# A change to a kernel

A Trainium2 kernel in raw Bass. Each change is traced through the code before it is run; then its result is given, and at the end why.

## The inputs

From the reference program:

~~~python
D_MODEL = 2048
BATCH = 1
SEQ = 512
DEPTH = 1
DEC_BATCH = 8
DEC_SEQ = 8
PAST_LEN = 2048
PAGE_SIZE = 128
N_HEADS = 8
QK_NOPE_DIM = 128
QK_ROPE_DIM = 64
V_HEAD_DIM = 128
Q_RANK = 512
KV_RANK = 256
MLA_WIDTH = N_HEADS * V_HEAD_DIM
MLA_SCALE = (QK_NOPE_DIM + QK_ROPE_DIM) ** -0.5
ROPE_THETA = 10000.0
Q_BLOCK = 128
POOL_GROUPS = 4
POOL_WINDOWS = (2, 4, 8, 16)
POOL_GROUP_DIM = 128
POOL_WIDTH = POOL_GROUPS * POOL_GROUP_DIM
POOL_STATE_LEN = 15
MEM_TOKENS = 256
MEM_HEADS = 4
MEM_HEAD_DIM = 128
MEM_WIDTH = MEM_HEADS * MEM_HEAD_DIM
D_MIX = MLA_WIDTH + POOL_WIDTH + MEM_WIDTH
D_IN = Q_RANK + KV_RANK + QK_ROPE_DIM + POOL_WIDTH + MEM_WIDTH + D_MIX
SPLIT_POINTS = (Q_RANK, Q_RANK + KV_RANK, Q_RANK + KV_RANK + QK_ROPE_DIM,
                Q_RANK + KV_RANK + QK_ROPE_DIM + POOL_WIDTH,
                Q_RANK + KV_RANK + QK_ROPE_DIM + POOL_WIDTH + MEM_WIDTH)
RMS_EPS = 1e-6
kernel_name = "hymba_mla_pool_memory_decode_step"
~~~

The reference program's inputs, by name, type and shape:

~~~text
x_prompt: float32 [1, 512, 2048]
x_sample: float32 [8, 8, 2048]
mem_prompt: float32 [1, 256, 2048]
cache_ckv: float32 [1, 160, 128, 256]
cache_krope: float32 [1, 160, 128, 64]
page_table: int32 [8, 16]
state_pool: float32 [1, 8, 15, 512]
cache_mem_k: float32 [1, 8, 256, 4, 128]
cache_mem_v: float32 [1, 8, 256, 4, 128]
attn_norm: float32 [1, 2048]
mem_norm: float32 [1, 2048]
w_in: float32 [1, 2048, 3904]
q_a_norm: float32 [1, 512]
w_q_b: float32 [1, 512, 8, 192]
kv_a_norm: float32 [1, 256]
w_k_b: float32 [1, 256, 8, 128]
w_v_b: float32 [1, 256, 8, 128]
w_pool: float32 [1, 4, 128, 128]
pool_scale: float32 [1, 512]
w_mem_kv: float32 [1, 2048, 1024]
w_out: float32 [1, 2048, 2048]
final_norm: float32 [2048]
~~~

## The kernel

This version passes the check below. Parts that the changes do not touch are left out, as marked.

~~~python
import math
from contextlib import ExitStack
import numpy as np
import concourse.bass as bass
from concourse import mybir
F32 = mybir.dt.float32
F32R = mybir.dt.float32r
I32 = mybir.dt.int32
ALU = mybir.AluOpType
ACT = mybir.ActivationFunctionType
AX = mybir.AxisListType.X
P = 128
D = 2048
SEQ = 512
DB, DS = 8, 8
NS = DB * DS
T = SEQ + NS
# ... lines 18 to 20 left out
PAST, PAGE = 2048, 128
NPAGE = PAST // PAGE
NH, NOPE, ROPE, DV = 8, 128, 64, 128
QR, KVR = 512, 256
# ... lines 25 to 45 left out
def f32(ap):
    return ap.bitcast(F32)
# ... lines 48 to 66 left out
class Map:
    def __init__(self, nc, start):
        self.nc, self.at = nc, start
    def __call__(self, name, shape, dtype=F32):
        one = place(self.nc, self.at, name, shape, dtype)
        self.at += 4 * math.prod(shape[1:])
        return one
# ... lines 74 to 76 left out
    def sem(self, name):
        one = self.held.enter_context(self.nc.semaphore(name))
        self.used.append(one)
        return one
# ... lines 81 to 84 left out
        for one in self.old_used:
# ... lines 86 to 113 left out
    before = u - (HI if u < FIRST + SPL else SPL)
# ... lines 115 to 122 left out
def split_lo(dve, s, u0, u1, lo=0):
    for u in range(u0, u1):
        dve.wait_ge(s.w_hi, u + 1)
        w = unit_width(u)
        dve.tensor_tensor(s.wlo[:, u % RAW, lo:w], s.wraw[:, u % RAW, lo:w], f32(hi_slot(s, u)[:, lo:w]),
                          ALU.subtract).then_inc(s.w_lo, 1)
# ... lines 129 to 135 left out
def front_stage(nc, a, s):
    with ExitStack() as ctx:
        sem = s.sem
        xraw, xhi, xlo, gx = s.xraw, s.xhi, s.xlo, s.gx
        at = Map(nc, 0)
# ... lines 141 to 150 left out
        at = Map(nc, mem)
# ... lines 152 to 161 left out
        def by_seq(ap):
            return ap[:, UPAD + SEQ:ULEN].rearrange("p (b t) -> p b t", t=UEXT)
# ... lines 164 to 173 left out
        tail, tail_sb, st_in = sem("p_tail"), sem("p_tail_sb"), sem("p_state_in")
# ... lines 175 to 189 left out
        with nc.Block() as block:
            @block.sync
            def _(sp):
# ... lines 193 to 234 left out
                sp.wait_ge(tail_sb, 2)
                sp.dma_start(a["o_pool_p"], xnat[0:STATE, 0, 0:GR * P]).then_inc(out, 16)
                for b in range(DB):
                    sp.dma_start(a["o_pool_s"][b, STATE - DS:STATE, :],
                                 xnat[DS * b:DS * b + DS, 1, 0:GR * P]).then_inc(out, 16)
# ... lines 240 to 246 left out
            def _(pool):
# ... lines 248 to 250 left out
                pool.memset(s.kvn[:, 4, :], 0.0).then_inc(prep, 1)
# ... lines 252 to 263 left out
                pool.tensor_tensor(k1, t[0], t[1], ALU.subtract).then_inc(rope, 1)
                pool.tensor_tensor(k2, t[2], t[3], ALU.add).then_inc(rope, 1)
                pool.wait_ge(st_in, 16)
                pool.memset(U[:, :, 0:UPAD], 0.0).then_inc(prep, 1)
                for g in range(GR):
                    src = s0[:, DB * STATE * g:DB * STATE * (g + 1)].rearrange("p (b t) -> p b t", t=STATE)
                    pool.tensor_copy(by_seq(U[:, g, :])[:, :, 0:STATE], src).then_inc(prep, 1)
                n = 0
                for g in range(GR):
# ... lines 273 to 279 left out
                    for level in range(g + 1):
                        sh = 1 << level
                        lo += sh
                        pool.tensor_tensor(nxt[:, lo:ULEN], cur[:, lo:ULEN], cur[:, lo - sh:ULEN - sh],
                                           ALU.add).then_inc(win, 1)
# ... lines 285 to 296 left out
            def _(act):
# ... lines 298 to 323 left out
                for c, (k0, k1) in enumerate(X_CHUNKS):
                    act.wait_ge(xt_landed[c], 16)
                    for k in range(k0, k1):
# ... lines 327 to 333 left out
                        if k % KV_K == KV_K - 1 or k == KD - 1:
                            act.wait_ge(x_hi, k + 1)
                            part = unit_rows(k // KV_K)
                            act.activation(xs[:, part, 0:NS], f32(xhi[:, part, SEQ:T]), ACT.Copy).then_inc(xs_hi, 1)
# ... lines 338 to 373 left out
                for j in range(GR - 1, FRONT):
                    u = BASE + 2 * j + 2
                    split_hi(act, s, u, u + 2)
                    if j == 7:
                        act.wait_ge(tail, 1)
                        act.activation(xnat[0:STATE, 0, 0:GR * P], k4[0:STATE, 2, :], ACT.Copy).then_inc(tail_sb, 1)
                        act.activation(xnat[0:NS, 1, 0:GR * P], k4[0:NS, 3, :], ACT.Copy).then_inc(tail_sb, 1)
# ... lines 381 to 388 left out
            def _(dve):
# ... lines 390 to 400 left out
                dve.tensor_tensor(s.wlo[:, 0, 0:KV], s.wraw[:, 0, 0:KV], f32(hi_slot(s, 0)[:, 0:KV]), ALU.subtract).then_inc(w0_lo, 1)
                for k in range(KD):
# ... lines 403 to 407 left out
                    dve.scalar_tensor_tensor(out=xlo[:, k, :], in0=xraw[:, k, :], scalar=gx[:, k:k + 1],
                                             in1=f32(xhi[:, k, :]), op0=ALU.mult, op1=ALU.subtract).then_inc(x_lo, 1)
                    if k % KV_K == KV_K - 1 or k == KD - 1:
                        dve.wait_ge(x_lo, k + 1)
                        part = unit_rows(k // KV_K)
                        dve.tensor_copy(xs[:, part, NS:2 * NS], f32(xlo[:, part, SEQ:T])).then_inc(xs_lo, 1)
                def memory(k):
                    dve.wait_ge(m_hi, k + 1)
                    dve.scalar_tensor_tensor(out=mlo[:, k, :], in0=mraw[:, k, :], scalar=gmem[:, k:k + 1],
                                             in1=f32(mhi[:, k, :]), op0=ALU.mult, op1=ALU.subtract).then_inc(m_lo, 1)
                    split_lo(dve, s, mem_unit(k), mem_unit(k) + 1)
                def u_evac(g):
# ... lines 420 to 426 left out
                    dve.tensor_tensor(by_seq(U[:, g, :])[:, :, STATE:UEXT],
                                      acc[:, 1, SEQ - TH:TH].rearrange("p (b t) -> p b t", t=DS),
                                      rbc[:, 1, SEQ - TH:TH].rearrange("p (b t) -> p b t", t=DS), ALU.mult).then_inc(u_ready, 1)
                    dve.tensor_tensor(us[:, g, :], acc[:, 1, SEQ - TH:TH], rbc[:, 1, SEQ - TH:TH], ALU.mult).then_inc(u_ready, 1)
                for i in range(MIXED):
                    memory(2 * i)
                    memory(2 * i + 1)
                    if i == 0:
# ... lines 435 to 437 left out
                        dve.tensor_tensor(s.kvn[0:NS, 4, :], kv_bank(4)[0:NS], th[0:NS, 0:KV], ALU.add).then_inc(kv_raw, 1)
                        for r in range(4):
                            dve.tensor_copy(s.kvn[:, r, :], kv_bank(r)).then_inc(kv_raw, 1)
                    if i == 2:
                        dve.wait_ge(bc, 1)
                        dve.tensor_copy(rbc[:].rearrange("p a b -> p (a b)"), k4[:, 2:4, :].rearrange("p a b -> p (a b)")[:, 0:T]).then_inc(bc_out, 1)
# ... lines 444 to 450 left out
                    if i == 1:
# ... lines 452 to 457 left out
                        for r in range(TT):
                            m = rows(r)
                            dve.tensor_scalar(s.kvn[0:m, r, :], s.kvn[0:m, r, :], rx[0:m, 3, r:r + 1], None, ALU.mult).then_inc(kv_z, 1)
# ... lines 461 to 474 left out
                    if i == 4:
                        dve.wait_ge(wp_hi, 1)
                        dve.tensor_tensor(wpl[:], wpr[:], f32(wph[:]), ALU.subtract).then_inc(wp_lo, 1)
# ... lines 478 to 480 left out
                for j in range(GR - 1, FRONT):
# ... lines 482 to 491 left out
                    if j in QA:
                        dve.tensor_tensor(halves(s.zq[:, QA.index(j), :]), acc, rbc[:], ALU.mult).then_inc(z_out, 1)
# ... lines 494 to 503 left out
                    if 0 <= g < GR:
# ... lines 505 to 510 left out
                        dve.scalar_tensor_tensor(out=wide[:, 0:SEQ], in0=sm[:, UPAD:UPAD + SEQ], scalar=1.0 / GW[g],
                                                 in1=U[:, g, UPAD:UPAD + SEQ], op0=ALU.mult, op1=ALU.subtract).then_inc(chain, 1)
# ... lines 513 to 519 left out
                        dve.tensor_tensor(dlo[:], wide[:, 0:T], f32(dhi[:]), ALU.subtract).then_inc(diff, 1)
# ... lines 521 to 621 left out
PW = 2 * KVR + PAGE
KW = PW - KVR
# ... lines 624 to 626 left out
KEYS = PAST + NS
HEAD_W = 6 * P
DENSE = 4 * (2 * TH + GT * T + T + RAW * SLOT + SPL * SLOT + KD * T + KD)
# ... lines 630 to 634 left out
def middle_stage(nc, a, s):
    with ExitStack() as ctx:
        sem = s.sem
# ... lines 638 to 645 stand in the diff
        mx, st = at("s_max", [P, 8]), at("s_stat", [P, 8])
        kr_raw = at.at
        kraw = at("k_raw", [P, KRING, 4, KW])
        kr = at("kr_hl", [P, 2, 512], F32R)
        kth = at("kt_hi", [P, HRING, 2, 512], F32R)
        v_raw = at.at
# ... lines 652 to 661 stand in the diff
        sq, v, root, r = at("zq_sq", [P, 4, T]), at("qv", [P, T]), at("qroot", [P, T]), at("qr", [P, T])
        rt = place(nc, kr_raw + 2 * 4 * 4 * KW, "rope_tmp", [NS, 4, NH * 32])
# ... lines 664 to 669 stand in the diff
        assert at.at <= v_raw
        s.early = DENSE + kr_raw, DENSE + at.at
        at = Map(nc, kr_raw)
        s.wqr_lo = at("wqr_lo", [P, 4, NH * ROPE], F32R)
        at.at = kr_raw + 8 * NH * ROPE * 4
        s.wvb_lo, s.wqk_lo = at("wvb_lo", [P, 2, NH * DV], F32R), at("wqk_lo", [P, 2, HEAD_W], F32R)
        ps = lambda n, sh: ctx.enter_context(nc.psum_tensor(n, sh, F32))
# ... lines 677 to 682 stand in the diff
        qn_ps, qn_sb, lat_ps, lat_hi, lat_lo = sem("q_qnp"), sem("q_qns"), sem("q_latp"), sem("q_lathi"), sem("q_latlo")
        rope_ps, roped, qrt_ps, qrt_hi, qrt_lo = sem("q_ropep"), sem("q_roped"), sem("q_qrtp"), sem("q_qrthi"), sem("q_qrtlo")
        kt_ps, kt_sb, vs_done = sem("q_ktp"), sem("q_kts"), sem("q_vs")
        s.middle_sums = z[:, (2 * FEATS - 1) % 3, 0:TH]
        half, z_out, bent, gated = sem("f_half"), sem("f_zout"), sem("f_bent"), sem("f_gated")
# ... lines 688 to 694 stand in the diff
        pv, o_low, o_sb, ot_ps, ot_sb = sem("s_pv"), sem("s_olow"), sem("s_osb"), sem("s_otps"), sem("s_otsb")
        def by_seq(ap, par):
            return ap.rearrange("p (h b t) -> p b h t", h=NH, b=DB)[:, par::2, :, :]
# ... lines 698 to 703 stand in the diff
        def keys_t(t, n):
            return t[:, n % KRING, :, 0:KVR].rearrange("p j (c k) -> p j c k", c=2)
        def key_rope(t, n):
            return t[:, n % KRING, :, KVR:KW]
        def gate_slot(j):
            return (j - GATE[0] + GR) % GT
        with nc.Block() as block:
            @block.sync
            def _(sp):
                page = {}
                def load_keys(n):
                    if n >= KRING:
                        sp.wait_ge(sc_ps, n - KRING + 1)
                    for j in range(4):
                        page[n, j] = sp.value_load(pages[0:1, 4 * n + j:4 * n + j + 1], min_val=0, max_val=a["cache"].shape[0] - 1)
                        sp.dma_start(kraw[:, n % KRING, j, :],
                                     a["cache"][bass.ds(page[n, j], 1), :, KVR:PW].rearrange("o p c -> (o p) c")).then_inc(k_in[n % KRING], 16)
                def load_values(m):
                    if m >= VRING:
                        sp.wait_ge(pv, m - VRING + 1)
                    for j in range(4):
                        sp.dma_start(vraw[:, m % VRING, j, :],
                                     a["cache"][bass.ds(page.pop((m, j)), 1), :, 0:KVR].rearrange("o p c -> (o p) c")).then_inc(v_in[m % VRING], 16)
# ... lines 727 to 746 left out
                for i in range(2):
                    sp.dma_start(msk[NS * i:NS * i + NS, :], a["new_mask"]).then_inc(msk_in, 16)
# ... lines 749 to 756 left out
                for n in range(STEPS):
                    if n + KRING < QUADS:
                        load_keys(n + KRING)
# ... lines 760 to 766 stand in the diff
                        sp.wait_ge(sc_ps, QUADS)
                        sp.dma_start(s.wqr[:], a["w_qr"]).then_inc(wqr_in, 16)
                        sp.dma_start(s.wvb[:], a["w_vb"]).then_inc(s.wvb_in, 16)
                        for h in range(2):
                            sp.dma_start(s.wqk[:, h, :], a["w_qk"][h]).then_inc(s.wqk_in[h], 16)
# ... lines 772 to 777 stand in the diff
                    for p in range(p0, p1):
                        if p % 2:
                            u = FIRST + p // 2 + SPL
# ... lines 781 to 794 left out
                def keys_hi(n):
                    act.wait_ge(k_in[n % KRING], 64 * (n // KRING + 1))
                    if n >= 2:
                        act.wait_ge(sc_ps, n - 1)
# ... lines 799 to 805 left out
                def exps(b, part):
                    at = mine(b, 0)
                    e = sc[at, 1024 * part:(1024, KEYS)[part]]
                    act.activation(e, e, ACT.Exp, bias=st[at, 1:2], scale=SCALE, accum_out=st[at, 2 + part:3 + part]).then_inc(exped, 1)
                act.activation(sq[:, 0:3, new], s.zq[:, 0:3, new], ACT.Square).then_inc(squared, 1)
                act.activation(sq[:, 0:3, old], s.zq[:, 0:3, old], ACT.Square).then_inc(squared, 1)
# ... lines 812 to 818 stand in the diff
                act.activation(root[:, old], v[:, old], ACT.Sqrt).then_inc(rooted, 1)
                fill(0, 8)
                act.wait_ge(lat_ps, 1)
# ... lines 822 to 831 stand in the diff
                fill(9, QPARTS)
                for n in range(STEPS):
                    b, q = divmod(n, 4)
                    if n + 1 < QUADS:
                        keys_hi(n + 1)
                    if n < QUADS:
                        act.wait_ge(sc_ps, n + 1)
# ... lines 839 to 847 stand in the diff
                    fill(p0, min(p0 + 1, p1))
                    if n == STEPS - 3:
                        act.wait_ge(wqr_in, 16)
                        act.activation(s.wqr_hi[:], s.wqr[:], ACT.Copy).then_inc(wqr_done, 1)
                    if q == 0 and 2 <= b <= DB + 1:
# ... lines 853 to 855 left out
                        act.activation(ol[:], p_o[NS:2 * NS, 0:KVR], ACT.Copy).then_inc(o_low, 1)
                    if q == 0 and 1 <= b <= DB:
                        act.wait_ge(pa_ps, b)
                        act.activation(pt[:, 0:8, 0:NS], p_p[:].rearrange("p (g r) -> p g r", g=8), ACT.Copy).then_inc(pt_hi, 1)
                    if q == 1 and 1 <= b <= DB:
                        act.wait_ge(pb_ps, b)
# ... lines 862 to 868 stand in the diff
                    m = n - VLAG + 1
                    if 0 <= m < QUADS:
                        values_hi(m)
# ... lines 872 to 877 left out
            def _(dve):
# ... lines 879 to 884 left out
                def tlink(ins):
                    t[0] += 1
                    ins.then_inc(tchain, 1)
                    dve.wait_ge(tchain, t[0])
                def fill_sums(p0, p1):
                    for p in range(p0, p1):
                        j, hf = FRONT + p // 4, p % 2
                        if p % 4 == 1 and p >= 4 and j - 1 in GATE:
# ... lines 893 to 895 left out
                            dve.scalar_tensor_tensor(out=g, in0=th[:], scalar=1.0, in1=g, op0=ALU.add, op1=ALU.mult).then_inc(gated, 1)
# ... lines 897 to 919 left out
                def keys_lo(n):
                    dve.wait_ge(kt_hi, 2 * n + 1)
                    dve.tensor_tensor(kr[ROPE:P, n % 2, :].rearrange("p (j k) -> p j k", j=4), key_rope(kraw, n)[ROPE:P],
                                      f32(kr[ROPE:P, n % 2, :]).rearrange("p (j k) -> p j k", j=4), ALU.subtract).then_inc(kr_lo, 1)
                    dve.wait_ge(kt_hi, 2 * n + 2)
                    dve.tensor_tensor(keys_t(klo, n), keys_t(kraw, n),
                                      f32(kth[:, n % 2, :, :]).rearrange("p c (j k) -> p j c k", j=4), ALU.subtract).then_inc(kt_lo, 1)
                def values_lo(m):
                    dve.wait_ge(v_hi, m + 1)
                    dve.tensor_tensor(vlo[:, m % VRING, :, :], vraw[:, m % VRING, :, :], f32(vh[:, m % HRING, :, :]),
                                      ALU.subtract).then_inc(v_lo, 1)
                dve.wait_ge(s.w_used, FIRST)
# ... lines 932 to 938 stand in the diff
                    dve.wait_ge(pre, 1)
                    dve.tensor_tensor(sq[:, 0, cols], sq[:, 0, cols], sq[:, 1, cols], ALU.add).then_inc(pre, 1)
                dve.wait_ge(summed, 1)
                link(dve.tensor_scalar(v[:, new], p_m[:, 0:NS], 1.0 / QR, EPS, ALU.mult, ALU.add))
# ... lines 943 to 946 left out
                for k in range(4):
                    dve.scalar_tensor_tensor(out=s.zq[:, k, new], in0=s.zq[:, k, new], scalar=gq[:, k:k + 1], in1=r[:, new],
                                             op0=ALU.mult, op1=ALU.mult).then_inc(normed, 1)
                dve.wait_ge(summed, 2)
                dve.tensor_scalar(v[:, old], p_p[:], 1.0 / QR, EPS, ALU.mult, ALU.add).then_inc(varied, 1)
                fill(0, 4)
# ... lines 953 to 959 stand in the diff
                for k in range(4):
                    dve.scalar_tensor_tensor(out=s.zq[:, k, old], in0=s.zq[:, k, old], scalar=gq[:, k:k + 1], in1=r[:, old],
                                             op0=ALU.mult, op1=ALU.mult).then_inc(normed, 1)
                fill(4, 6)
                dve.wait_ge(rope_ps, 1)
                rope_heads(dve, link, p_p[0:NS, :].rearrange("p (h c) -> p h c", h=NH), cs[:], sn[:],
                           [rt[:, j, :].rearrange("p (h c) -> p h c", h=NH) for j in range(4)], qrt[:], NH, roped)
# ... lines 967 to 978 stand in the diff
                dve.wait_ge(msk_in, 32)
                for n_ in range(STEPS):
# ... lines 981 to 983 left out
                    if n_ < QUADS:
# ... lines 985 to 987 left out
                        at = mine(b, 0)
                        dve.tensor_tensor_reduce(out=sc[at, 512 * q:512 * q + 512], in0=p_s[at, n_ % 2, :],
                                                 in1=low[at, :], scale=1.0, scalar=-3.0e38, op0=ALU.add, op1=ALU.max,
                                                 accum_out=mx[at, q:q + 1]).then_inc(sc_sb, 1)
                    if q == 3 and b < DB:
                        dve.wait_ge(sc_sb, n_ + 1)
# ... lines 994 to 1002 stand in the diff
                    p0, p1 = parts_by(n_), parts_by(n_ + 1)
                    if n_:
                        fill_units(min(parts_by(n_ - 1) + 1, p0), p0)
                    fill(p0, min(p0 + 1, p1))
                    if q == 0 and 2 <= b <= DB + 1:
                        dve.wait_ge(o_low, b - 1)
                        dve.wait_ge(inv, b - 1)
                        tlink(dve.tensor_tensor(ol[:], p_o[0:NS, 0:KVR], ol[:], ALU.add))
# ... lines 1011 to 1017 stand in the diff
                        dve.tensor_tensor(pt[:, 0:8, NS:2 * NS], p_p[:].rearrange("p (g r) -> p g r", g=8),
                                          f32(pt[:, 0:8, 0:NS]), ALU.subtract).then_inc(pt_lo, 1)
                    if q == 1 and 2 <= b <= DB + 1:
                        dve.wait_ge(ot_ps, b - 1)
                        for c in range(2):
                            dve.tensor_copy(s.olt[:, c, :, b - 2, :],
                                            p_m[:, NS * (2 + c):NS * (3 + c)].rearrange("p (h t) -> p h t", h=NH)).then_inc(ot_sb, 1)
                    if q == 1 and 1 <= b <= DB:
                        dve.wait_ge(pt_hi, 3 * b - 1)
                        dve.tensor_tensor(pt[:, 8:16, NS:2 * NS], p_p[:].rearrange("p (g r) -> p g r", g=8),
                                          f32(pt[:, 8:16, 0:NS]), ALU.subtract).then_inc(pt_lo, 1)
                        e = mine(b - 1, 0)
                        dve.wait_ge(exped, 2 * b)
                        tlink(dve.tensor_tensor(st[e, 4:5], st[e, 2:3], st[e, 3:4], ALU.add))
# ... lines 1032 to 1035 left out
                    if n_ == STEPS - 2:
                        dve.wait_ge(wqr_done, 1)
                        dve.tensor_tensor(s.wqr_lo[:], s.wqr[:], f32(s.wqr_hi[:]), ALU.subtract).then_inc(wqr_done, 1)
# ... lines 1039 to 1042 left out
                dve.wait_ge(ot_sb, 2 * DB)
            @block.tensor
            def _(pe):
# ... lines 1046 to 1063 left out
                for c in range(2):
                    pe.transpose(p_s[:, 0, NS * c:NS * c + NS], s.kvn[0:NS, 4, P * c:P * c + P], s.ident[0:NS, 0:NS])
                pe.transpose(p_s[0:ROPE, 0, 2 * NS:3 * NS], s.kvn[0:NS, 4, KVR:KV], s.ident[0:NS, 0:NS]).then_inc(kt_ps, 1)
                fill(0, 1)
                pe.wait_ge(pre_new, 2)
                pe.matmul(p_m[:, 0:NS], s.ones[:], sq[:, 0, new], start=True, stop=True).then_inc(summed, 1)
# ... lines 1070 to 1075 left out
                for h in range(NH):
                    for k in range(4):
                        last = pe.matmul(p_o[:, NS * h:NS * h + NS], wqn[:, k, NOPE * h:NOPE * h + NOPE],
                                         s.zq[:, k, SEQ:T], start=k == 0, stop=k == 3)
# ... lines 1080 to 1083 left out
                for k in range(4):
                    last = pe.matmul(p_p[0:NS, :], s.zq[:, k, SEQ:T], wqr[:, k, :], start=k == 0, stop=k == 3)
# ... lines 1086 to 1089 left out
                pe.wait_ge(kt_sb, 2)
                for h in range(NH):
                    for c in range(2):
                        last = pe.matmul(p_s[:, c, NS * h:NS * h + NS], wkt[:, h, P * c:P * c + P],
                                         qn[:, NS * h:NS * h + NS], start=True, stop=True)
                last.then_inc(lat_ps, 1)
                fill(8, 9)
                pe.wait_ge(roped, 4)
                for h in range(NH):
                    last = pe.transpose(p_m[:, NS * h:NS * h + NS], qrt[:, h, :], s.ident[0:NS, 0:NS])
# ... lines 1100 to 1102 left out
                pe.wait_ge(qrt_lo, 2)
                for n in range(STEPS):
                    b, q = divmod(n, 4)
                    p0, p1 = parts_by(n), parts_by(n + 1)
                    if n < QUADS:
# ... lines 1108 to 1112 left out
                        out = p_s[:, n % 2, :]
                        for c in range(2):
                            pe.matmul(out, ql[:, b, c, :], kth[:, n % 2, c, :], start=c == 0, stop=False)
# ... lines 1116 to 1132 stand in the diff
                            last = pe.transpose(p_m[:, NS * (2 + c):NS * (3 + c)], ol[:, P * c:P * c + P], s.ident[0:NS, 0:NS])
                        last.then_inc(ot_ps, 1)
                    if q == 1 and 1 <= b <= DB:
                        pe.wait_ge(pt_lo, 3 * b - 2)
                        for g in range(8):
                            last = pe.transpose(p_p[:, NS * g:NS * g + NS], sc[mine(b - 1, 0), P * (8 + g):P * (9 + g)],
                                                s.ident[mine(b - 1, 0), mine(b - 1, 0)])
                        last.then_inc(pb_ps, 1)
                    m = n - VLAG
                    if 0 <= m < QUADS:
                        if m % 4 == 0:
                            pe.wait_ge(pt_lo, 3 * (m // 4) + 1)
                            if m:
                                pe.wait_ge(o_sb, m // 4)
                        if m % 4 >= 2:
                            pe.wait_ge(pt_lo, 3 * (m // 4) + m % 4)
                        pe.wait_ge(v_lo, m + 1)
                        for j in range(4):
                            g = 4 * (m % 4) + j
# ... lines 1152 to 1164 stand in the diff
                        if b >= 2:
                            pe.wait_ge(pt_lo, 3 * (b - 1))
                        for g in range(8):
                            last = pe.transpose(p_p[:, NS * g:NS * g + NS], sc[mine(b - 1, 0), P * g:P * g + P], s.ident[mine(b - 1, 0), mine(b - 1, 0)])
                        last.then_inc(pa_ps, 1)
                    fill(min(p0 + 1, p1), p1)
def rope_heads(dve, link, q, cos, sin, tmp, out, heads, roped):
# ... lines 1172 to 1177 left out
    for o in (0, ROPE):
        dve.tensor_tensor(out[:, :, o:o + 32], tmp[0], tmp[1], ALU.subtract).then_inc(roped, 1)
        dve.tensor_tensor(out[:, :, o + 32:o + 64], tmp[2], tmp[3], ALU.add).then_inc(roped, 1)
def newton(dve, link, v, t, out):
    link(dve.tensor_tensor(t, out, out, ALU.mult))
    link(dve.tensor_tensor(t, t, v, ALU.mult))
    link(dve.tensor_scalar(t, t, -0.5, 1.5, ALU.mult, ALU.add))
# ... lines 1185 to 1187 left out
QROW = DS + P
# ... lines 1189 to 1206 left out
        at = lambda off, name, shape, dtype=F32R: place(nc, off, name, shape, dtype)
# ... lines 1208 to 1223 left out
def attention_stage(nc, a, s):
    with ExitStack() as ctx:
        sem = s.sem
        W = HEAD_W
        wr, wl = s.wqk, s.wqk_lo
        at = Map(nc, 0)
# ... lines 1230 to 1238 left out
        msk = at("causal", [P, SEQ])
# ... lines 1240 to 1242 left out
        at = Map(nc, s.early[1])
        operands = at.at
        wvh = at("wvb_hi", [P, 2, NH * DV], F32R)
        qrt, tmp = at("qr_tok_p", [P, 2, NH, ROPE]), at("rope_tmp_p", [P, 4, NH * 32])
        pr = at("probs", [P, 2, TRI[4]])
        pth, ptl = at("pt_hi", [P, 11 * P], F32R), at("pt_lo", [P, 11 * P], F32R)
        at = Map(nc, operands)
        qmh, qml = at("qm_hi", [P, MH, SEQ], F32R), s.qm_lo
        kmh, kml = at("km_hi", [P, MH, MT], F32R), at("km_lo", [P, MH, MT], F32R)
        at = Map(nc, s.early[0])
# ... lines 1253 to 1255 left out
        at = Map(nc, 0)
        qp, pp = at("q_pad", [P, 16 * QROW]), at("p_pad", [P, 2, 4 * MROW])
        gp, od = s.gp, s.od
        ps = lambda n, sh: ctx.enter_context(nc.psum_tensor(n, sh, F32))
        p_t, p_s, p_qk, p_o = ps("pa_t", [P, 2, 512]), ps("pa_s", [P, 3, 512]), ps("pa_qk", [P, 2, 512]), ps("pa_o", [P, 512])
# ... lines 1261 to 1269 left out
        sc_ps, nmax, exped, inv, scaled = sem("a_scps"), sem("a_nmax"), sem("a_exp"), sem("a_inv"), sem("a_scaled")
# ... lines 1271 to 1329 left out
        def slot_free(eng, u):
# ... lines 1331 to 1334 left out
            elif u < 2:
                eng.wait_ge(sc_ps, 4 * NH)
# ... lines 1337 to 1352 left out
        with nc.Block() as block:
            @block.sync
            def _(sp):
# ... lines 1356 to 1365 left out
                sp.dma_start(msk[:], a["causal"]).then_inc(msk_in, 16)
# ... lines 1367 to 1381 left out
                sp.wait_ge(sc_ps, 4 * NH)
# ... lines 1383 to 1409 left out
                sp.dma_start(yt.y3[0:NS, 4, :], a["x"][SEQ:T, 512 * 3:D]).then_inc(g_in, 16)
# ... lines 1411 to 1429 left out
            def _(act):
                def latents(k):
                    act.activation(qah[:, k, :], s.zq[:, k, 0:SEQ], ACT.Copy).then_inc(qa_hi, 1)
# ... lines 1433 to 1436 left out
                def rope_high(i):
                    rows = slice(P * i, P * i + P)
                    act.wait_ge(tq_ps, i + 1)
                    act.activation(qst[0:ROPE, 0::2, rows], tq_pairs(0, i), ACT.Copy).then_inc(tq_hi, 1)
                    act.activation(qst[ROPE:P, 1::2, rows], tq_pairs(1, i), ACT.Copy).then_inc(tq_hi, 1)
                    act.activation(qst[0:ROPE, 1::2, rows], tq_pairs(1, i), ACT.Copy).then_inc(tq_hi, 1)
# ... lines 1443 to 1447 left out
                def queries_keys(h, j):
                    act.wait_ge(qk_ps, qk_count(h, j))
                    if h:
                        act.wait_ge(sc_ps, 4 * h)
                    act.activation(qkh[:, j, :], qk_bank(h, j), ACT.Copy).then_inc(qk_hi, 1)
                def exps(h, i):
                    act.wait_ge(nmax, 4 * h + i + 1)
                    act.activation(p_rows(h, i), p_rows(h, i), ACT.Exp, bias=st[:, h % 2, 0, i:i + 1], scale=-1.0,
                                   accum_out=st[:, h % 2, 1, i:i + 1]).then_inc(exped, 1)
# ... lines 1457 to 1522 left out
                def sample_high(k):
# ... lines 1524 to 1528 left out
                    act.activation(yt.ms[:, k, 0:NS], s.mix[:, k, SEQ:T], ACT.Copy).then_inc(y_shi, 1)
# ... lines 1530 to 1547 left out
                act.activation(kst[0:ROPE, :], p_s[0:ROPE, 2, :], ACT.Copy).then_inc(kr_hi, 1)
                act.activation(kst[ROPE:P, :], p_s[0:ROPE, 2, :], ACT.Copy).then_inc(kr_hi, 1)
# ... lines 1550 to 1661 left out
            def _(dve):
                def out_low(u):
# ... lines 1664 to 1666 left out
                    dve.tensor_tensor(lo_[:], yt.raw[:, u % ORAW, :], f32(hi_[:]), ALU.subtract).then_inc(y_lo, 1)
                def mix_low(k):
                    dve.wait_ge(y_mhi, k + 1)
                    mix_free(dve, k)
                    dve.tensor_tensor(yt.ml[k][:], s.mix[:, k, 0:SEQ], f32(yt.mh[k][:]), ALU.subtract).then_inc(y_mlo, 1)
                def sample_low(k):
                    dve.wait_ge(y_shi, k + 1)
                    dve.tensor_tensor(yt.ms[:, k, NS:2 * NS], s.mix[:, k, SEQ:T], f32(yt.ms[:, k, 0:NS]), ALU.subtract).then_inc(y_slo, 1)
# ... lines 1675 to 1679 left out
                def add(b):
# ... lines 1681 to 1683 left out
                    for i in range(TT):
                        v = columns(i, b)
                        dve.tensor_tensor(v, v, y_bank(b, i)[0:y_rows(i), :], ALU.add).then_inc(added, 1)
                    dve.wait_ge(lowd, b + 1)
                    dve.wait_ge(added, 6 * b + 5)
                    dve.tensor_tensor(v, v, yt.low, ALU.add).then_inc(added, 1)
                def latents(k, n):
                    dve.wait_ge(qa_hi, n + 1)
                    dve.tensor_tensor(qal[:, k, 0:SEQ], s.zq[:, k, 0:SEQ], f32(qah[:, k, :]), ALU.subtract).then_inc(qa_lo, 1)
                def rope(i):
# ... lines 1694 to 1706 left out
                    dve.tensor_tensor(qrt[:, i % 2, :, 0:32], t[0], t[1], ALU.subtract).then_inc(roped, 1)
                    dve.wait_ge(q_read, 4 * i + 4)
                    dve.tensor_tensor(qrt[:, i % 2, :, 32:64], t[2], t[3], ALU.add).then_inc(roped, 1)
                def values_low(i):
                    for j in range(2):
                        dve.wait_ge(v_hi, 2 * i + j + 1)
                        dve.tensor_tensor(v_out(vl, i, j), v_bank(i, j), f32(v_out(vh, i, j)), ALU.subtract).then_inc(v_lo, 1)
                def rope_low(i):
                    rows = slice(P * i, P * i + P)
                    dve.wait_ge(tq_hi, 3 * i + 3)
                    dve.tensor_tensor(qst[ROPE:P, 0::2, rows], tq_pairs(0, i), f32(qst[0:ROPE, 0::2, rows]), ALU.subtract).then_inc(tq_lo, 1)
                    dve.tensor_tensor(qst[ROPE:P, 1::2, rows], tq_pairs(1, i), f32(qst[ROPE:P, 1::2, rows]), ALU.subtract).then_inc(tq_lo, 1)
                def weights(h):
                    dve.wait_ge(w_hi, h + 1)
                    dve.tensor_tensor(wl[:, h % 2, :], wr[:, h % 2, :], f32(wh[:, h % 2, :]), ALU.subtract).then_inc(w_lo, 1)
# ... lines 1722 to 1946 left out
            def _(pe):
# ... lines 1948 to 1998 left out
                def scores(h, i):
# ... lines 2000 to 2249 left out
        sem = s.sem
# ... lines 2251 to 2362 left out
~~~

## The check

Each version is built for the chip and then run in the instruction-level simulator with its race detector on. The run must end, and the outputs must be finite and agree with the reference within bounds. A version can fail by a data race, a semaphore race, a deadlock, NaN or inf, wrong values, a read of memory that it has not written, or a refusal by the build. The simulator fills memory that was never written with NaN and refuses most reads of bytes that still belong to an earlier tile. The race detector takes semaphore waits and drains, with what follows from them, as order. Queue order serves between TensorE's matmuls and transposes, except in the row-tile case below; on another engine it does not order a compute instruction's write after an earlier compute instruction's read, whatever the distance. It also counts as data races, when nothing orders them, two engines on one PSUM bank and 32-partition quadrant, reads included; two matmuls from different row tiles of one tiling mode into one bank and quadrant; and two Pool instructions in which different Q7 cores both read or both write the same 16 partitions, the cores being counted from each operand's start partition. A wait on an engine's compute instruction covers its earlier compute instructions. Most reads of SBUF or PSUM bytes last written under another tensor's name are refused, padding included.

## Change 1, to the kernel above

~~~diff
--- before.py
+++ after.py
@@ -638,8 +638,8 @@
         xhi, xlo, rbc, gt, th = s.xhi, s.xlo, s.rbc, s.gt, s.th
         at = Map(nc, 0)
         ql, qrs = at("q_lat", [P, DB, 2, 2 * NS], F32R), at("q_rope", [P, DB, 2 * NS], F32R)
-        ckt_s, krt_s = at("ckt_s", [P, 2 * NS]), at("krt_s", [ROPE, NS])
-        vs_hi, vs_lo = at("vs_hi", [NS, KVR], F32R), at("vs_lo", [NS, KVR], F32R)
+        ckt_s, krt_s = at("ckt_s", [P, 2 * NS]), at("krt_s", [P, NS])
+        vs_hi, vs_lo = at("vs_hi", [P, KVR], F32R), at("vs_lo", [P, KVR], F32R)
         pages = at("pages", [1, DB * NPAGE], I32)
         msk = at("new_mask", [P, 2 * NS - DS])
         gq, cs, sn = at("g_q", [P, 4]), at("cos_s", [NS, 32]), at("sin_s", [NS, 32])
@@ -652,10 +652,10 @@
         vraw = at("v_raw", [P, VRING, 4, KVR])
         vh = at("v_hi", [P, HRING, 4, KVR], F32R)
         low = at("s_low", [P, 512])
-        sc = at("scores", [P, KEYS])
+        sc = at("scores", [P, KEYS + NS])
         pt = at("probs_t", [P, NPAGE + 1, 2 * NS], F32R)
         ol, inv_s = at("o_lat", [NS, KVR]), at("s_inv", [NS, 8])
-        ttmp = at("tail_tmp", [P, NS])
+        tails = s.zq[:, :, SEQ:T]
         klo = place(nc, kr_raw, "k_lo", [P, KRING, 4, KW], F32R)
         vlo = place(nc, v_raw, "v_lo", [P, VRING, 4, KVR], F32R)
         at = Map(nc, kr_raw + 2 * 4 * 4 * KW)
@@ -664,6 +664,8 @@
         at = Map(nc, v_raw)
         wqn, wqr, wkt = at("wqn", [P, 4, NH * NOPE]), at("wqr", [P, 4, NH * ROPE]), at("wkt", [P, NH, KVR])
         qn, qrt = at("qn_s", [P, NH * NS]), at("qr_tok", [NS, NH, 2 * ROPE])
+        at = Map(nc, v_raw)
+        qraw, rraw = at("q_raw", [P, 2, DB // 2, 2 * NS]), at("qr_raw", [P, DB // 2, 2 * NS])
         at = Map(nc, kr_raw)
         s.wqr, s.wqr_hi, s.wvb, s.wqk = (at("wqr_p", [P, 4, NH * ROPE]), at("wqr_hi", [P, 4, NH * ROPE], F32R),
                                          at("wvb_p", [P, 2, NH * DV]), at("wqk_raw", [P, 2, HEAD_W]))
@@ -677,6 +679,7 @@
         z, p_s, p_p, p_o, p_m = ps("z3", [P, 3, 512]), ps("ps_s", [P, 2, 512]), ps("ps_p", [P, 512]), ps("ps_o", [P, 512]), ps("ps_m", [P, 512])
         w_in, tab, pg_in, msk_in = [sem(f"q_w{i}") for i in range(3)], sem("q_tab"), sem("q_pages"), sem("s_mask")
         new, old = slice(SEQ, T), slice(0, SEQ)
+        zeros = sem("s_zeros")
         squared, summed, chain, rooted, normed = sem("q_sq"), sem("q_sum"), sem("q_chain"), sem("q_root"), sem("q_norm")
         zq_out = sem("q_zqout")
         varied, pre_new, pre_old = sem("q_var"), sem("q_prenew"), sem("q_preold")
@@ -688,7 +691,7 @@
         k_in, v_in = [sem(f"s_kin{i}") for i in range(KRING)], [sem(f"s_vin{i}") for i in range(VRING)]
         kt_hi, kt_lo, kr_lo, v_hi, v_lo = sem("s_kthi"), sem("s_ktlo"), sem("s_krlo"), sem("s_vhi"), sem("s_vlo")
         sc_ps, sc_low, sc_sb = sem("s_scps"), sem("s_sclow"), sem("s_scsb")
-        tail_ps, tail_low, tail_sb, tchain, exped = sem("s_tailps"), sem("s_taillow"), sem("s_tailsb"), sem("s_chain"), sem("s_exp")
+        tail_ps, tail_out, tail_sb, tchain, exped = sem("s_tailps"), sem("s_tailout"), sem("s_tailsb"), sem("s_chain"), sem("s_exp")
         nmax, inv = sem("s_nmax"), sem("s_inv")
         wqr_in, wqr_done = sem("o_wqrin"), sem("o_wqr")
         pa_ps, pb_ps, pc_ps, pt_hi, pt_lo = sem("s_paps"), sem("s_pbps"), sem("s_pcps"), sem("s_pthi"), sem("s_ptlo")
@@ -698,6 +701,8 @@
         def hl(ap, part, par):
             lo = NS * (part ^ par)
             return ap[:, par::2, lo:lo + NS].rearrange("p b (h t) -> p b h t", h=NH)
+        def pairs(ap, par):
+            return ap[:, :, NS * par:NS * par + NS].rearrange("p j (h t) -> p j h t", h=NH)
         def mine(b, part):
             lo = NS * ((b % 2) ^ part)
             return slice(lo, lo + NS)
@@ -760,7 +765,7 @@
                     m = n - 2
                     if 0 <= m < QUADS:
                         if m == 0:
-                            sp.wait_ge(sc_ps, 1)
+                            sp.wait_ge(tail_ps, 1)
                         load_values(m)
                     refill(parts_by(n), parts_by(n + 1))
                     if n == QUADS:
@@ -772,6 +777,12 @@
             @block.gpsimd
             def _(pool):
                 s.zero_old(pool)
+                pool.memset(krt_s[ROPE:P, :], 0.0).then_inc(zeros, 1)
+                pool.memset(f32(vs_hi[NS:P, :]), 0.0).then_inc(zeros, 1)
+                pool.memset(f32(vs_lo[NS:P, :]), 0.0).then_inc(zeros, 1)
+                pool.wait_ge(zeros, 3)
+                pool.wait_ge(lat_ps, 1)
+                pool.memset(sc[:, KEYS:KEYS + NS], 0.0).then_inc(zeros, 1)
             @block.scalar
             def _(act):
                 def fill_units(p0, p1):
@@ -812,7 +823,7 @@
                 act.wait_ge(zq_out, 1)
                 act.activation(sq[:, 3, new], s.zq[:, 3, new], ACT.Square).then_inc(squared, 1)
                 act.activation(sq[:, 3, old], s.zq[:, 3, old], ACT.Square).then_inc(squared, 1)
-                act.activation(vs_hi[:], s.kvn[0:NS, 4, 0:KVR], ACT.Copy).then_inc(vs_done, 1)
+                act.activation(vs_hi[0:NS, :], s.kvn[0:NS, 4, 0:KVR], ACT.Copy).then_inc(vs_done, 1)
                 act.wait_ge(chain, 1)
                 act.activation(root[:, new], v[:, new], ACT.Sqrt).then_inc(rooted, 1)
                 act.wait_ge(varied, 1)
@@ -822,10 +833,12 @@
                 for c in range(2):
                     for par in range(2):
                         act.activation(hl(ql[:, :, c, :], 0, par), by_seq(p_s[:, c, :], par), ACT.Copy).then_inc(lat_hi, 1)
+                        act.activation(pairs(qraw[:, c, :, :], par), by_seq(p_s[:, c, :], par), ACT.Copy).then_inc(lat_hi, 1)
                 fill(8, 9)
                 act.wait_ge(qrt_ps, 1)
                 for par in range(2):
                     act.activation(hl(qrs[:], 0, par), by_seq(p_m[:], par), ACT.Copy).then_inc(qrt_hi, 1)
+                    act.activation(pairs(rraw[:], par), by_seq(p_m[:], par), ACT.Copy).then_inc(qrt_hi, 1)
                 act.wait_ge(normed, 8)
                 act.wait_ge(roped, 4)
                 keys_hi(0)
@@ -839,9 +852,9 @@
                         if n:
                             act.wait_ge(sc_sb, n)
                         act.activation(low[mine(b, 0), :], p_s[mine(b, 1), n % 2, :], ACT.Copy).then_inc(sc_low, 1)
-                    if q == 0 and b < DB:
-                        act.wait_ge(tail_ps, b + 1)
-                        act.activation(ttmp[mine(b, 0), :], p_m[mine(b, 1), 0:NS], ACT.Copy).then_inc(tail_low, 1)
+                    if n == 0:
+                        act.wait_ge(tail_ps, 1)
+                        act.activation(tails[:], p_m[:, 0:DB // 2 * NS].rearrange("p (j k) -> p j k", k=NS), ACT.Copy).then_inc(tail_out, 1)
                     p0, p1 = parts_by(n), parts_by(n + 1)
                     if n:
                         fill_units(min(parts_by(n - 1) + 1, p0), p0)
@@ -862,7 +875,7 @@
                         act.activation(pt[:, 8:16, 0:NS], p_p[:].rearrange("p (g r) -> p g r", g=8), ACT.Copy).then_inc(pt_hi, 1)
                     if q == 2 and 1 <= b <= DB:
                         act.wait_ge(pc_ps, b)
-                        act.activation(pt[0:NS, 16, 0:NS], p_m[0:NS, NS:2 * NS], ACT.Copy).then_inc(pt_hi, 1)
+                        act.activation(pt[:, 16, 0:NS], p_m[:, NS:2 * NS], ACT.Copy).then_inc(pt_hi, 1)
                     fill_gates(min(p0 + 1, p1), p1)
                     if n == STEPS - 1:
                         fill_units(min(p0 + 1, p1), p1)
@@ -932,7 +945,7 @@
                 dve.tensor_tensor(s.zq[:, 3, :].rearrange("p (a b) -> p a b", a=2), s.front_sums, rbc[:], ALU.mult).then_inc(zq_out, 1)
                 dve.wait_ge(kt_ps, 1)
                 dve.tensor_copy(ckt_s[:], p_s[:, 0, 0:2 * NS]).then_inc(kt_sb, 1)
-                dve.tensor_copy(krt_s[:], p_s[0:ROPE, 0, 2 * NS:3 * NS]).then_inc(kt_sb, 1)
+                dve.tensor_copy(krt_s[0:ROPE, :], p_s[0:ROPE, 0, 2 * NS:3 * NS]).then_inc(kt_sb, 1)
                 for n_, (cols, pre) in enumerate(((new, pre_new), (old, pre_old))):
                     dve.wait_ge(squared, n_ + 3)
                     dve.tensor_tensor(sq[:, 0:2, cols], sq[:, 0:2, cols], sq[:, 2:4, cols], ALU.add).then_inc(pre, 1)
@@ -953,7 +966,7 @@
                 dve.wait_ge(qn_ps, 1)
                 dve.tensor_copy(qn[:], p_o[:]).then_inc(qn_sb, 1)
                 dve.wait_ge(vs_done, 1)
-                dve.tensor_tensor(vs_lo[:], s.kvn[0:NS, 4, 0:KVR], f32(vs_hi[:]), ALU.subtract).then_inc(vs_done, 1)
+                dve.tensor_tensor(vs_lo[0:NS, :], s.kvn[0:NS, 4, 0:KVR], f32(vs_hi[0:NS, :]), ALU.subtract).then_inc(vs_done, 1)
                 dve.wait_ge(rooted, 2)
                 link(dve.reciprocal(r[:, old], root[:, old]))
                 newton(dve, link, v[:, old], root[:, old], r[:, old])
@@ -967,12 +980,12 @@
                 fill(6, 8)
                 for c in range(2):
                     for par in range(2):
-                        dve.wait_ge(lat_hi, 2 * c + 2)
-                        dve.tensor_tensor(hl(ql[:, :, c, :], 1, par), by_seq(p_s[:, c, :], par), f32(hl(ql[:, :, c, :], 0, par)),
+                        dve.wait_ge(lat_hi, 4 * c + 2 * par + 2)
+                        dve.tensor_tensor(hl(ql[:, :, c, :], 1, par), pairs(qraw[:, c, :, :], par), f32(hl(ql[:, :, c, :], 0, par)),
                                           ALU.subtract).then_inc(lat_lo, 1)
                 for par in range(2):
-                    dve.wait_ge(qrt_hi, 2)
-                    dve.tensor_tensor(hl(qrs[:], 1, par), by_seq(p_m[:], par), f32(hl(qrs[:], 0, par)), ALU.subtract).then_inc(qrt_lo, 1)
+                    dve.wait_ge(qrt_hi, 2 * par + 2)
+                    dve.tensor_tensor(hl(qrs[:], 1, par), pairs(rraw[:], par), f32(hl(qrs[:], 0, par)), ALU.subtract).then_inc(qrt_lo, 1)
                 fill(8, 9)
                 keys_lo(0)
                 fill(9, QPARTS)
@@ -994,9 +1007,8 @@
                         tlink(dve.reduce_max(st[at, 0:1], mx[at, 0:5], AX))
                         dve.tensor_scalar(st[at, 1:2], st[at, 0:1], -SCALE, None, ALU.mult).then_inc(nmax, 1)
                     if q == 0 and b < DB:
-                        dve.wait_ge(tail_low, b + 1)
-                        tlink(dve.tensor_tensor(ttmp[at, :], p_m[at, 0:NS], ttmp[at, :], ALU.add))
-                        dve.tensor_tensor_reduce(out=sc[at, PAST:KEYS], in0=ttmp[at, :], in1=msk[at, NS - DS - DS * b:2 * NS - DS - DS * b],
+                        dve.wait_ge(tail_out, 1)
+                        dve.tensor_tensor_reduce(out=sc[at, PAST:KEYS], in0=tails[at, b // 2, :], in1=msk[at, NS - DS - DS * b:2 * NS - DS - DS * b],
                                                  scale=1.0, scalar=-3.0e38, op0=ALU.add, op1=ALU.max,
                                                  accum_out=mx[at, 4:5]).then_inc(tail_sb, 1)
                         dve.wait_ge(tail_sb, b + 1)
@@ -1011,7 +1023,7 @@
                         dve.tensor_scalar(ol[:], ol[:], inv_s[:, b % 2:b % 2 + 1], None, ALU.mult).then_inc(o_sb, 1)
                     if q == 2 and 1 <= b <= DB:
                         dve.wait_ge(pt_hi, 3 * b)
-                        dve.tensor_tensor(pt[0:NS, 16, NS:2 * NS], p_m[0:NS, NS:2 * NS], f32(pt[0:NS, 16, 0:NS]),
+                        dve.tensor_tensor(pt[:, 16, NS:2 * NS], p_m[:, NS:2 * NS], f32(pt[:, 16, 0:NS]),
                                           ALU.subtract).then_inc(pt_lo, 1)
                     if q == 0 and 1 <= b <= DB:
                         dve.wait_ge(pt_hi, 3 * b - 2)
@@ -1116,17 +1128,15 @@
                             pe.matmul(out.rearrange("p (j k) -> p j k", j=4), ql[:, b, c, :],
                                       klo[:, n % KRING, :, P * c:P * c + P], start=False, stop=False)
                         pe.matmul(out, qrs[:, b, :], kr[:, n % 2, :], start=False, stop=True).then_inc(sc_ps, 1)
-                    if q == 0 and b < DB:
-                        if b >= 2:
-                            pe.wait_ge(pt_lo, 3 * (b - 1))
-                        if b >= 3:
-                            pe.wait_ge(ot_sb, 2 * (b - 2))
-                        for c in range(2):
-                            pe.matmul(p_m[:, 0:NS], f32(ql[:, b, c, :]), ckt_s[:, NS * c:NS * c + NS], start=c == 0, stop=False)
-                        pe.matmul(p_m[:, 0:NS], f32(qrs[0:ROPE, b, :]), krt_s[:], start=False, stop=True).then_inc(tail_ps, 1)
+                    if n == 0:
+                        pe.wait_ge(zeros, 1)
+                        for j in range(DB // 2):
+                            out = p_m[:, NS * j:NS * j + NS]
+                            for c in range(2):
+                                pe.matmul(out, qraw[:, c, j, :], ckt_s[:, NS * c:NS * c + NS], start=c == 0, stop=False)
+                            last = pe.matmul(out, rraw[:, j, :], krt_s[:], start=False, stop=True)
+                        last.then_inc(tail_ps, 1)
                     fill(p0, min(p0 + 1, p1))
-                    if q == 1 and 1 <= b < DB:
-                        pe.wait_ge(tail_sb, b + 1)
                     if q == 1 and 2 <= b <= DB + 1:
                         pe.wait_ge(o_sb, b - 1)
                         for c in range(2):
@@ -1152,13 +1162,17 @@
                             pe.matmul(p_o[:, 0:KVR], pt[:, g, :], vh[:, m % HRING, j, :], start=g == 0, stop=False)
                             last = pe.matmul(p_o[:, 0:KVR], pt[:, g, :], vlo[:, m % VRING, j, :], start=False, stop=False)
                         if m % 4 == 3:
-                            pe.matmul(p_o[:, 0:KVR], pt[0:NS, 16, :], vs_hi[:], start=False, stop=False)
-                            last = pe.matmul(p_o[:, 0:KVR], pt[0:NS, 16, :], vs_lo[:], start=False, stop=True)
+                            pe.wait_ge(zeros, 3)
+                            pe.matmul(p_o[:, 0:KVR], pt[:, 16, :], vs_hi[:], start=False, stop=False)
+                            last = pe.matmul(p_o[:, 0:KVR], pt[:, 16, :], vs_lo[:], start=False, stop=True)
                         last.then_inc(pv, 1)
                     if q == 2 and 1 <= b <= DB:
                         if b >= 2:
                             pe.wait_ge(ot_sb, 2 * (b - 1))
-                        pe.transpose(p_m[0:NS, NS:2 * NS], sc[mine(b - 1, 0), PAST:KEYS],
+                        else:
+                            pe.wait_ge(tail_out, 1)
+                            pe.wait_ge(zeros, 4)
+                        pe.transpose(p_m[:, NS:2 * NS], sc[mine(b - 1, 0), PAST:PAST + P],
                                      s.ident[mine(b - 1, 0), mine(b - 1, 0)]).then_inc(pc_ps, 1)
                     if q == 0 and 1 <= b <= DB:
                         pe.wait_ge(exped, 2 * b)
~~~

### Trace

1. Hunks in order.
- Allocation: `krt_s`, `vs_hi`, `vs_lo` get 128 partitions, with the same bytes per partition.
- `sc` becomes [P, 2176], `ttmp` goes, and `tails = s.zq[:, :, SEQ:T]`.
- `qraw`, `rraw` are placed at `v_raw`. New semaphore `zeros`, `tail_low` becomes `tail_out`, new helper `pairs`.
- SP: the first value load waits `tail_ps` 1 instead of `sc_ps` 1.
- Pool: four memsets, counted by `zeros`.
- ACT: `vs_hi[0:NS]`, extra copies into `qraw`/`rraw` with doubled `lat_hi`/`qrt_hi`, one tail copy at n = 0, and a full-partition `pt[:, 16]`.
- DVE: `krt_s[0:ROPE]`, `vs_lo[0:NS]`, low parts from `qraw`/`rraw`, tails from `tails`, full `pt[:, 16]`.
- PE: all tails at n = 0 as four groups in `p_m[:, 0:256]`, `tail_sb` and two other waits removed, K = 128 for the new values, and a 128-column transpose.

2. Space. `sc` grows by 64 words and `ttmp` frees 64 words. The sum is unchanged.

3. `qraw` takes 2*4*128*4 = 4096 bytes and `rraw` 2048, so both lie in the first 6144 bytes of `wqn` (16384 bytes). Is `wqn` still being read? ACT writes after `act.wait_ge(lat_ps, 1)`. The `wqn` matmuls precede the latents on PE, and MATMULs complete in order. Closed by that wait.

4. Shapes of the copies. `pairs(qraw[:, c, :, :], par)` is [P,4,8,8], and `by_seq(p_s[:, c, :], par)` is batches par::2, so also [P,4,8,8]. Batch 2j+par lands in pair j at columns 64*par. `rraw` has the same form from `p_m[:]`, whose 128 rows come from transposes of `qrt[:, h, :]`, 128 wide.

5. Counts. `lat_hi` goes hl 1, raw 2, hl 3, raw 4, then 5 to 8. DVE waits 4c+2par+2 = 2, 4, 6, 8, so each wait covers both of its sources. `qrt_hi` reaches 4, with waits 2 and 4. Each semaphore has one incrementing engine.

6. Does ACT's second PSUM read finish before PE rewrites `p_s` or `p_m`? PE waits `qrt_lo` 2. DVE reaches it only after `lat_hi` 8 and `qrt_hi` 4. All reads of both banks are therefore done before n = 0.

7. Value loads over `qraw`. At n = 2 SP waits `tail_ps` 1, after which the four PE groups have read `qraw` and `rraw`. DVE's reads lie before `qrt_lo` 2, which PE awaited. The next load, at n = 3, is behind the same wait. Beyond its old waits, PE at n = 0 needs only the Pool's first memset, so no cycle forms.

8. Tail arithmetic. For pair j, `qraw[:, c, j, :]` against `ckt_s` gives rows 0-63 for batch 2j and 64-127 for 2j+1. That equals `mine(b, 0)` with `tails[at, b // 2, :]`. The rope term uses K = 128: rows 64-127 of `rraw` are the duplicate rope and `krt_s[ROPE:P]` is zero, under `pe.wait_ge(zeros, 1)`. Rows 0-63 of `krt_s` predate `qrt_lo` on DVE. Operands are fp32 on both sides. The groups run one after another in one bank. Each start clears bits, not finished data, as the Trainium skill's PSUM page states, so groups 0 to 2 keep their sums.

9. `tails` overwrites normalised queries. PE reads of `s.zq[:, k, SEQ:T]` end before `tail_ps`. DVE's writes are covered by `act.wait_ge(normed, 8)`. ACT's own squares were awaited by DVE before `normed`. Later printed readers take only 0:SEQ. The name stays `s.zq`, so no foreign-name read arises. ACT reads `p_m[:, 0:256]`, fully written, into [P,4,64].

10. DVE tail: `tail_out` 1 precedes every read. For b = 2 it writes `sc[0:64, PAST:KEYS]`, last read by the PE transpose of batch 0 at n = 6. DVE waited `pt_hi` 3 there. For b = 7 the analogous wait is `pt_hi` 18 for batch 5. `mx` column 4 was read by a tlinked `reduce_max`. Ordered.

11. Removed PE waits: `pt_lo` 3(b-1), `ot_sb` 2(b-2), `tail_sb` b+1. Which `p_m` writes lean on them?
- n = 6, b = 1: the `pc` transpose into columns 64-127 waits `tail_out` 1, and there is no other reader since n = 0.
- n = 9, b = 2: transposes wait `o_sb` 1. DVE produces it at n = 8, after its `pc` subtraction at n = 6, which itself waited ACT's `pt_hi` 3.
- n = 10: waits `ot_sb` 2, the copies of n = 9.
- Middle, b = 5: `o_sb` 4 at n = 21, `ot_sb` 8 at n = 22.
- Last, n = 37, b = 9: `o_sb` 8 covers the `pc` reads of n = 34.
The bank stays exclusive. `sc` tail exponents reach PE through `exped` 2b at q = 0, before q = 2.

12. Widened transpose. `sc[mine, PAST:PAST + P]` spans 2048 to 2176, exactly the new width, and yields [128, 64]. Columns 2112 to 2175 are Pool's zeros. PE waits `zeros` 4 once and later trips follow. `exps` ends at KEYS and leaves the pad alone. `pt[:, 16]` rows 64-127 become zero, and hi minus copy is zero. `vs_hi`/`vs_lo` rows 64-127 are zero, under `zeros` 3.

13. Pool cores. The three first memsets start at partition 64 and the fourth at 0, so different cores write partitions 64-127. `pool.wait_ge(zeros, 3)` separates them.

14. Does the pad overlay a live tensor when Pool writes it after `lat_ps` 1? From `v_raw`: `wqn` 0-16384, `wqr` to 24576, `wkt` to 32768, `qn` to 34816, `qrt` to 38912. The pad starts at VRING*4096 + HRING*4096 + 2048 + 8448. With HRING = 2 and VRING = 3 it is 30976 to 31232, inside `wkt`, whose last read is the latent matmul. That is what `lat_ps` orders. With VRING = 4 it is 35072, inside `qrt`, which PE reads only later, and that would race. VRING is left out. The choice of `lat_ps` matches 3, but this stays open.

15. Memset legality. Pool writes SBUF, in an fp32 view of the float32r buffers `vs_hi`, `vs_lo`. Whether the builder objects to a float32r operand not produced as such is not stated by the Trainium skill. The value zero needs no rounding. Whether the first memsets meet a front-stage leftover rests on left-out placement. `ql` and its neighbours share that region.

16. Weighing. Counts, bank order and arithmetic all hold. The riskiest new access is the Pool memset of `sc[:, KEYS:KEYS + NS]`, closed by `pool.wait_ge(lat_ps, 1)` if the pad lies in `wkt`. The next risk is the float32r memset. The forecast is a pass, with a data race as the main alternative.

Verdict before the run: it passes the check (chance of passing: 77 in 100).

### Result

The version passed the check. It also gave the right result on a Trainium2 chip.

## Why change 1 passed

A near version failed with a data race:

~~~text
RaceCondition: Serialization hazard (Pool instruction with Q7 core 0 writing SBUF partitions 64-79 then Pool instruction with Q7 core 4 writing SBUF partitions 64-79): the earlier instruction is Pool instruction #42 and engine Pool is only synchronized with Pool instructions through #39 when the current instruction issues; two Q7 cores both reading, or both writing, the same 16 SBUF partitions at the same time can corrupt data and hang the Pool engine (seen on trn2 hardware). Make the Pool engine wait for the earlier instruction's completion before it issues the current one.
Earlier instruction:
[cut]
~~~

From that version to this one:

~~~diff
--- before.py
+++ after.py
@@ -781,4 +781,5 @@
                 pool.memset(f32(vs_hi[NS:P, :]), 0.0).then_inc(zeros, 1)
                 pool.memset(f32(vs_lo[NS:P, :]), 0.0).then_inc(zeros, 1)
+                pool.wait_ge(zeros, 3)
                 pool.wait_ge(lat_ps, 1)
                 pool.memset(sc[:, KEYS:KEYS + NS], 0.0).then_inc(zeros, 1)
~~~

The easiest place to break is the Pool sequence. Three memsets write from partition 64: `krt_s[ROPE:P, :]`, `f32(vs_hi[NS:P, :])` and `f32(vs_lo[NS:P, :])`, as ROPE = NS = 64. The fourth, `sc[:, KEYS:KEYS + NS]`, starts at partition 0. Cores are counted from the start partition of the operand, so core 0 writes partitions 64-79 in the first three and core 4 writes them in the fourth.

The rule comes from the check and the message: two Pool instructions in which different cores write the same 16 partitions need a wait for the earlier one's completion, even when the bytes differ. The Trainium skill's GPSIMD page agrees that consecutive Pool instructions are no barrier between cores.

`pool.wait_ge(zeros, 3)` supplies that order. The near version lacked only this line. Its message names core 0 and then core 4 on partitions 64-79, with Pool instruction #42 not yet synchronized. The pair is likely the `vs_lo` memset and the `sc` memset. `pool.wait_ge(lat_ps, 1)` did not help, because nothing printed makes PE wait on `zeros` before it increments `lat_ps`.

The trace in hindsight. The forecast was right. Step 13 decided it: start partitions 64 and 0, different cores, and the wait that separates them. No step in it fails. The recounts agree: `lat_hi` waits 2, 4, 6, 8; `pt_hi` 18 for batch 5; `o_sb` 8 at n = 37 against reads at n = 34; pad offset 30976 for the assumed rings.

Step 14 rested on guessed values of HRING and VRING, and step 15 on left-out placement. The pass rules out the race that step 14 feared inside `qrt`, and shows that the fp32 memset of the float32r buffers builds and that the early memsets meet no unordered access. Step 16 ranked the overlay of the pad first and did not name the core split again, the risk that the near run shows to be real.

To carry over. When a change adds Pool instructions with different start partitions, work out which core serves each 16 partitions, counted from each operand's start. Where two different cores write the same 16, look for a Pool wait that covers the earlier instruction, or a drain, between them, even if the buffers are distinct.
